# A change to a kernel

A Trainium2 kernel in raw Bass for eight cores. Each change is traced through the code before it is run; then its result is given, and at the end why.

## The inputs

From the reference program:

~~~python
D_MODEL = 1024
BATCH = 8
SEQ = 8192
DEPTH = 1
DEC_BATCH = 8
DEC_SEQ = 2048
PAST_LEN = 128
GRID_W = 64
POOL_WIDTH = D_MODEL // 2
POOL_GROUPS = 4
POOL_GROUP_W = POOL_WIDTH // POOL_GROUPS
POOL_WINDOWS = (2, 4, 8, 16)
NA_HEADS = 8
NA_HEAD_DIM = 64
NA_WIDTH = NA_HEADS * NA_HEAD_DIM
NA_ROWS_MAX = 8
NA_COLS = 16
NA_KEY_COLS = 2 * NA_COLS
N_COL_BLOCKS = GRID_W // NA_COLS
D_FF = 4 * D_MODEL
N_BRANCH = 2
IN_WIDTH = POOL_WIDTH + 3 * NA_WIDTH + N_BRANCH * D_MODEL
RMS_EPS = 1e-6
NEG_INF = -1e30
kernel_name = "hybrid_pool_natten_encoder"
def setup_inputs(seed: int = 0) -> dict:
    key = jax.random.key(seed)
    ks = jax.random.split(key, 16)
    f32 = jnp.float32
    nrm = lambda k, shape, s: jax.random.normal(k, shape, f32) * s
    return {
        "x_prompt": nrm(ks[0], (BATCH, SEQ, D_MODEL), 1.0),
        "x_sample": nrm(ks[1], (DEC_BATCH, DEC_SEQ, D_MODEL), 1.0),
        "norm_mix": 1.0 + nrm(ks[2], (DEPTH, D_MODEL), 0.02),
        "w_in": nrm(ks[3], (DEPTH, D_MODEL, IN_WIDTH), D_MODEL ** -0.5),
        "b_gate": nrm(ks[4], (DEPTH, N_BRANCH * D_MODEL), 0.1),
        "w_pool_grp": nrm(ks[5], (DEPTH, POOL_GROUPS, POOL_GROUP_W, POOL_GROUP_W), POOL_GROUP_W ** -0.5),
        "pool_scale": 1.0 + nrm(ks[6], (DEPTH, POOL_WIDTH), 0.02),
        "w_pool_proj": nrm(ks[7], (DEPTH, POOL_WIDTH, D_MODEL), POOL_WIDTH ** -0.5),
        "rpb": nrm(ks[8], (DEPTH, NA_HEADS, 2 * NA_ROWS_MAX - 1, 2 * NA_COLS - 1), 0.1),
        "w_na_proj": nrm(ks[9], (DEPTH, NA_WIDTH, D_MODEL), NA_WIDTH ** -0.5),
        "w_out": nrm(ks[10], (DEPTH, D_MODEL, D_MODEL), D_MODEL ** -0.5),
        "norm_mlp": 1.0 + nrm(ks[11], (DEPTH, D_MODEL), 0.02),
        "w_ff1": nrm(ks[12], (DEPTH, D_MODEL, D_FF), D_MODEL ** -0.5),
        "w_ff2": nrm(ks[13], (DEPTH, D_FF, D_MODEL), D_FF ** -0.5),
        "norm_final": 1.0 + nrm(ks[14], (D_MODEL,), 0.02),
    }
~~~

## The kernel

This version passes the check below. Parts that the changes do not touch are left out, as marked.

~~~python
import contextlib
import numpy as np
import concourse.bass as bass
import concourse.mybir as mybir
from concourse.bass_utils import run_bass_kernel_spmd
F32 = mybir.dt.float32
BF16 = mybir.dt.bfloat16
ALU = mybir.AluOpType
AF = mybir.ActivationFunctionType
D = 1024
NB = 5
EPS = 1e-6
POOL_W = (2, 4, 8, 16)
BK, BV, BP, BQ = 0, 1, 2, 3
BG = (4, 5, 6, 7)
BPP, BNP = 8, 9
BWO = (10, 11)
NBLK = 28
class Prog:
    def __init__(self, nc):
        self.nc = nc
        self.stack = contextlib.ExitStack()
        self.eng = {}
        self.nsem = 0
        for name in ("pe", "act", "dve", "pool", "sp"):
            self.eng[name] = dict(ops=[], sem=self.new_sem("e_" + name), tick=0, known={}, snap=None)
# ... lines 27 to 32 left out
    def sb(self, name, shape, dtype):
        return self.stack.enter_context(self.nc.sbuf_tensor(name, shape, dtype))
    def op(self, eng, fn, reads=(), writes=(), dsem=None):
# ... lines 36 to 38 left out
        def need(tok):
# ... lines 40 to 43 left out
            if eng == "pe" and s is E["sem"]:
# ... lines 45 to 66 left out
        if dsem is None:
# ... lines 68 to 70 left out
        else:
            if dsem not in self.dsems:
                self.dsems[dsem] = [self.new_sem("d_" + dsem), 0]
            ds = self.dsems[dsem]
# ... lines 75 to 77 left out
        E["ops"].append(([(s, v) for (s, v, c) in waits.values()], fn, tok[0], amount))
# ... lines 79 to 85 left out
    def fence(self, eng, keys):
        E = self.eng[eng]
        known = E["known"]
        waits = {}
        for k in keys:
            toks = [self.lastw.get(k)] + list(self.readers.get(k, {}).values())
            for tok in toks:
                if tok is None:
                    continue
                s_, v, clk = tok
                sid = id(s_)
# ... lines 97 to 100 left out
        for sid, (s_, v, clk) in waits.items():
# ... lines 102 to 105 left out
                        known[k2] = v2
        if waits:
            E["snap"] = None
        E["ops"].append(([(s_, v) for (s_, v, c) in waits.values()], (lambda e: None), None, 0))
    def replay(self, name, e):
        for waits, fn, sem, amount in self.eng[name]["ops"]:
            for (s, v) in waits:
                e.wait_ge(s, v)
# ... lines 114 to 143 stand in the diff
    m = np.zeros((128, 4, 6, 128), np.float32)
    p = np.arange(128)[:, None]
    qr, qc = np.arange(128)[None, :] // 16, np.arange(128)[None, :] % 16
    for v in range(6):
        if VAR_OFF[v] == 2:
            kr, kc = p % 64 // 8, p // 64 * 8 + p % 8
        else:
            kr, kc = p // 16, p % 16
        cv = (kc >= qc, kc < qc, kc >= np.minimum(qc, 8), (kc >= 8) & (kc < qc + 8),
              (kc < 8) & (kc >= qc - 8), kc < np.maximum(qc, 8))[v]
        rows = (kr >= qr, kr < qr, kr < np.maximum(qr, 4), kr >= np.minimum(qr, 4))
        for k, rv in enumerate(rows):
            m[:, k, v, :] = rv & cv
    return m
def build_nc(seq_lens):
    nc = bass.Bass("TRN2", target_bir_lowering=False, dynamic_dma_scratch_size=4096)
    P = Prog(nc)
    NS_OF = [S // 512 for S in seq_lens]
    NS = sum(NS_OF)
    J = NS * 4
    dram = {}
    def din(name, shape):
        dram[name] = nc.dram_tensor(name, list(shape), F32, kind="ExternalInput").ap()
        return dram[name]
    xin, yout = [], []
    for i, S in enumerate(seq_lens):
        xin.append(din("x%d" % i, (S, D)))
    for i, S in enumerate(seq_lens):
        yout.append(nc.dram_tensor("y%d" % i, [S, D], F32, kind="ExternalOutput").ap())
    norm_mix = din("norm_mix", (D,))
    w_in = din("w_in", (D, 4096))
    b_gate = din("b_gate", (128, 16))
    w_grp = din("w_pool_grp", (4, 128, 128))
    pool_scale = din("pool_scale", (128, 4))
    w_pp = din("w_pool_proj", (512, D))
    rpb = din("rpb", (8, 15, 31))
    w_np = din("w_na_proj", (512, D))
    w_out = din("w_out", (D, D))
    norm_mlp = din("norm_mlp", (D,))
    w_ff1 = din("w_ff1", (D, 4096))
# ... lines 184 to 197 stand in the diff
    g2b = P.sb("g2b", [128, D], F32)
    nfb = P.sb("nfb", [128, D], F32)
    bgT = P.sb("bgT", [128, 16], F32)
    hbT = P.sb("hbT", [128, 16], F32)
    psT = P.sb("psT", [128, 4], F32)
    nhalf = P.sb("nhalf", [128, 1], F32)
    ssq = P.sb("ssq", [128, 8], F32)
    var = P.sb("var", [128, 8], F32)
    rstd = P.sb("rstd", [128, 8], F32)
    rec = P.sb("rec", [128, 2, 8], F32)
    xa = P.sb("xa", [128, 2, D], F32)
    xs = P.sb("xs", [128, 2, D], BF16)
# ... lines 210 to 216 stand in the diff
    oT = arena[:, 8192:10240].rearrange("p (c t) -> p c t", c=4)
    pooledT = arena[:, 10240:12288].rearrange("p (c t) -> p c t", c=4)
    HID = ["hid%d" % c for c in range(16)]
    HID_M = HID[0:8]
    xn2T = P.sb("xn2T", [128, 8, 512], BF16)
    gsc = P.sb("gsc", [128, 3072], F32)
    tg = gsc[:, 0:2048].rearrange("p (a b t) -> p a b t", a=2, b=2)
    ug = gsc[:, 2048:3072].rearrange("p (a t) -> p a t", a=2)
    rl = P.sb("rl", [128, 2, 512], F32)
    NPT = 4
    pt_ctr = [0]
    pTs = P.sb("pTs", [128, NPT, 1024], BF16)
    vst = P.sb("vst", [128, 4, 8, 65], BF16)
    otok = P.sb("otok", [128, 2, 512], BF16)
    xr = P.sb("xr", [128, 4, D], F32)
    wring = P.sb("wring", [128, NB, 4096], BF16)
    psum = P.stack.enter_context(nc.psum_tensor("psum", [128, 4096], F32))
    bank_ctr = [0]
    reserved = set()
    def nbank():
        while True:
            b = bank_ctr[0] % 8
            bank_ctr[0] += 1
            if b not in reserved:
                return b
    def pb(b, lo=0, hi=512):
        return psum[:, b * 512 + lo: b * 512 + hi]
    def pb16(b, n):
        return psum[:, b * 512: b * 512 + n // 2].bitcast(BF16)
    def cast(dst, src, key):
        P.op("pool", lambda e: e.dma_start(out=dst, in_=src, max_dma_last_dim=8192), writes=[key], dsem=key)
    def cast_block(dst, b, wkey):
        for (vf, src) in block_srcs(b):
            P.op("pool", lambda e, vf=vf, src=src: e.dma_start(out=vf(dst), in_=src, max_dma_last_dim=8192),
                 writes=[wkey], dsem=wkey)
    def keep_block(src, b, wkey):
        P.op("act", lambda e: e.dma_start(out=wbs[b], in_=src), reads=[wkey], writes=["wbs%d" % b], dsem="s_" + wkey)
    def kview(w, r0, c0, ncol=512):
        return w[r0:r0 + 1024, c0:c0 + ncol].rearrange("(kc p) n -> p kc n", p=128)
    def block_srcs(b):
        v8 = lambda t: t.rearrange("p (kc n) -> p kc n", kc=8)
        if b in (BK, BV, BP, BQ):
            return [(v8, kview(w_in, 0, {BK: 1024, BV: 1536, BP: 0, BQ: 512}[b]))]
        if b in BG:
            bi = BG.index(b)
            out = []
            for br in range(2):
                c0 = 2048 + br * 1024 + 2 * bi * 128
                out.append((lambda t, br=br: t.rearrange("p (kc br n) -> p kc br n", kc=8, br=2)[:, :, br, :],
                            kview(w_in, 0, c0, 256)))
            return out
        if b in (BPP, BNP):
            w = w_pp if b == BPP else w_np
            return [(lambda t: t.rearrange("p (kc n) -> p kc n", kc=4), w.rearrange("(kc p) n -> p kc n", p=128))]
        if b in BWO:
            return [(v8, kview(w_out, 0, BWO.index(b) * 512))]
        half, r = (b - 12) // 8, (b - 12) % 8
        if r < 4:
            return [(v8, kview(w_ff1, 0, (half * 4 + r) * 512))]
        ch, kg = (r - 4) // 2, (r - 4) % 2
        return [(v8, kview(w_ff2, (half * 2 + kg) * 1024, ch * 512))]
    def load(dst, src, key, slow=False):
        P.op("sp", lambda e: e.dma_start(out=dst, in_=src, allow_slow_non_contiguous=slow), writes=[key], dsem=key)
    XR4 = ["xr0", "xr1", "xr2", "xr3"]
# ... lines 281 to 287 stand in the diff
    EXPB = ["ex%d" % lo for lo in range(0, 128, 16)] + ["ey%d" % lo for lo in range(0, 128, 8)]
    def t_raw():
        rsrc = bass.AP(tensor=rpb.tensor, offset=14 * 31, ap=[[15 * 31, 8], [-31, 15], [1, 31]])
        P.op("sp", lambda e: e.dma_start(out=raw[0:120, 0:31], in_=rsrc), writes=["xr3"], dsem="rawrpb")
    def t_pad():
        for i0, i1 in ((0, 4), (19, 24)):
            w = (i1 - i0) * 16
            dst = bass.AP(tensor=bexp.tensor, offset=i0 * 16, ap=[[3 * 384, 128], [384, 3], [1, w]])
            P.op("sp", lambda e, dst=dst, w=w: e.dma_start(
                out=dst, in_=vst[:].rearrange("p t h d -> p (t h d)")[:, 0:3 * w].rearrange("p (j n) -> p j n", j=3)),
                reads=VST, writes=["bexz%d" % i0], dsem="bexz%d" % i0)
# ... lines 299 to 309 left out
        for o, off in enumerate(OFFS):
            src = bass.AP(tensor=pz.tensor, offset=pz.offset + 32 - off, ap=[pz.ap[0], [-1, 16], [1, 16]])
            P.op("dve", lambda e, o=o, src=src: e.tensor_copy(
                out=bq[:, o * 256:(o + 1) * 256].rearrange("p (c q) -> p c q", c=16), in_=src),
                reads=["rawp"], writes=["bq"])
        for h in range(8):
            for o0, no in ((0, 2), (2, 1)):
                off = h * 2 * 6144 if o0 == 0 else (16 + h) * 6144
                dst = bass.AP(tensor=bexp.tensor, offset=off + 4 * 16, ap=[[16, 15], [384, 16 * no], [1, 16]])
                P.op("sp", lambda e, h=h, dst=dst, o0=o0, no=no: e.dma_start(
                    out=dst, in_=raw[h * 15:(h + 1) * 15, 128:512].bitcast(BF16)[:, o0 * 256:(o0 + no) * 256].rearrange(
                        "p (c q) -> p c q", q=16)),
                    reads=["bq", "xr3"], writes=["bexw%d_%d" % (h, o0)], dsem="bexw")
    def t_gather():
        for h0, nh, q, key in ((0, 16, 16, "ex"), (16, 8, 8, "ey")):
            for half in range(128 // q // 8):
                for kr in range(8):
                    lo = half * 64 + kr * q
                    src = bass.AP(tensor=bexp.tensor, offset=h0 * 6144 + (7 - kr) * 16 + half * 8 * 384,
                                  ap=[[384, q], [6144, nh], [1, 256]])
                    P.op("sp", lambda e, src=src, lo=lo, q=q, h0=h0, nh=nh: e.dma_start(
                        out=expb[lo:lo + q, h0:h0 + nh], in_=src),
                        reads=BEXW, writes=[key + str(lo)], dsem="exb")
    def ex_view(o, rb):
        lo = (1 - rb) * 128
        if o == 2:
            return expb[:, 16:24, lo:lo + 128]
        return expb[:, 0:16, :].rearrange("p (h o) q -> p h o q", o=2)[:, :, o, lo:lo + 128]
    def t_kind(k):
        rb = (0, 1, 1, 0)[k]
        if k in (0, 2):
            dst, keys = tab[:, rb], ["tab%d" % rb]
        else:
            dst = arena[:, 0:6144].rearrange("p (v h q) -> p v h q", v=6, h=8)
            keys = HID
        for v in range(6):
# ... lines 346 to 352 stand in the diff
    def tab_set(first, last):
        want = {(0, 0): None if first else (3 if last else 0), (0, 1): 3 if last else 0,
                (1, 0): 2 if first else 1, (1, 1): None if last else (2 if first else 1)}
        todo = []
        for rb in range(2):
            new = [hf for hf in range(2) if tab_now[(rb, hf)] != want[(rb, hf)]]
            for hf in new:
# ... lines 360 to 366 left out
        for zero in (True, False):
            for rb, k, lo, n, v0, v1 in todo:
# ... lines 369 to 371 left out
                dst = tab[lo:lo + n, rb, v0:v1].rearrange("p v h q -> p (v h q)")
                if k is None:
                    P.op("dve", lambda e, dst=dst: e.memset(dst.bitcast(F32), 0.0), writes=[key])
                else:
                    P.op("sp", lambda e, dst=dst, k=k, lo=lo, n=n, v0=v0, v1=v1: e.dma_start(
                        out=dst, in_=tabd[k, lo:lo + n, v0 * 1024:v1 * 1024]),
                        reads=["tabd%d" % k], writes=[key], dsem=key)
    TABK = ["tab0", "tab1"]
    stage_of = [(i, ls) for i in range(len(seq_lens)) for ls in range(NS_OF[i])]
# ... lines 381 to 388 stand in the diff
    for n_ in range(16):
        keep_at[12 + n_] = 1 if n_ % 3 == 0 else 2
    uses = {}
    ws = dict(nload=0, nuse=0, free=list(range(NB)), slot_of={})
    def ws_fill(most=NB):
        while ws["free"] and most > 0 and ws["nload"] < len(order):
            i = ws["nload"]
            ws["nload"] += 1
            b = order[i]
            slot = ws["free"].pop(0)
            most -= 1
            ws["slot_of"][i] = slot
            if order[:i].count(b) <= keep_at[b] and b != BPP or b == BPP:
                cast_block(wring[:, slot, :], b, "wr%d" % slot)
            else:
                P.op("sp", lambda e, slot=slot, b=b: e.dma_start(out=wring[:, slot, :], in_=wbs[b]),
                     reads=["wbs%d" % b], writes=["wr%d" % slot], dsem="wl%d" % slot)
    def ws_acquire(b):
        i = ws["nuse"]
        assert order[i] == b, (i, order[i], b)
        assert i < ws["nload"], "weight block not prefetched"
        ws["nuse"] += 1
        slot = ws["slot_of"].pop(i)
        uses[b] = uses.get(b, 0) + 1
        if b != BPP and uses[b] - 1 == keep_at[b]:
            keep_block(wring[:, slot, :], b, "wr%d" % slot)
        return slot, "wr%d" % slot
    def ws_release(slot):
        ws["free"].append(slot)
        ws_fill()
    def wk8(slot):
        return wring[:, slot, :].rearrange("p (kc n) -> p kc n", kc=8)
# ... lines 421 to 423 left out
    def evac_copy(out, in_, reads, writes, eng=None):
        if eng is None:
            eng = "act" if evac_ctr[0] % 2 == 0 else "dve"
            evac_ctr[0] += 1
        if eng == "act":
            P.op("act", lambda e: e.copy(out=out, in_=in_), reads=reads, writes=writes)
        else:
            P.op("dve", lambda e: e.tensor_copy(out=out, in_=in_), reads=reads, writes=writes)
# ... lines 432 to 450 left out
        def f(e):
            ins = None
            for c in range(8):
                ins = e.transpose(out=pb16(b, 1024)[:, c * 128:(c + 1) * 128], in_=xsv[:, c * 128:(c + 1) * 128],
                                  identity=ident[:])
            return ins
# ... lines 457 to 459 left out
    def tile_rows(ap_list, j):
        i, ls = stage_of[j // 4]
        jl = ls * 4 + j % 4
        return ap_list[i][jl * 128:(jl + 1) * 128, :]
    def a_load(j):
        sl = j % 2
        P.op("sp", lambda e: e.dma_start(out=xa[:, sl, :], in_=tile_rows(xin, j)),
             writes=["xa%d" % sl], dsem="xa%d" % sl)
    def a_norm(j):
        sl = j % 2
        norm_prep(xa[:, sl, :], "xa%d" % sl, sl, g1b, "g1b", sl)
    def a_tr(j):
        us = (j // 2 + 1) % 4
        norm_tr(j % 2, xnT, ["xnT%d" % us], us * 256 + (j % 2) * 128)
    def blk_keys(blk):
        return ["xnT%d" % ((2 * blk) % 4), "xnT%d" % ((2 * blk + 1) % 4)]
    def k_back(blks, between=None):
        slot, wkey = ws_acquire(BK)
        W = wk8(slot)
        for blk in blks:
            if between is not None and blk != blks[0]:
                between()
            base = (2 * blk) % 4 * 256
            ks = blk % 2
            for c in range(4):
                b = nbank()
                def f(e, c=c, b=b, base=base):
                    ins = None
                    for k in range(8):
                        ins = e.matmul(out=pb(b), lhsT=W[:, k, c * 128:(c + 1) * 128], rhs=xnT[:, k, base:base + 512],
                                       start=(k == 0), stop=(k == 7))
                    return ins
                P.op("pe", f, reads=[wkey] + blk_keys(blk), writes=["ps%d" % b])
                pv = pb(b).rearrange("p (r c) -> p r c", c=64)
                evac_copy(kT[:, c, ks, 1:4, :].rearrange("p b (r q) -> p b r q", q=16),
                          pv[:, :, 8:56].rearrange("p r (b q) -> p b r q", q=16),
                          reads=["ps%d" % b], writes=["kT%d" % ks])
                evac_copy(kT[:, c, ks, 0, :].rearrange("p (a r q) -> p r a q", a=2, q=8),
# ... lines 498 to 537 stand in the diff
            def f(e, b=b, col=col):
                ins = None
                for k in range(8):
                    ins = e.matmul(out=pb(b), lhsT=xnT[:, k, col:col + 128], rhs=W[:, k, :],
# ... lines 542 to 548 stand in the diff
        pslot = pt_ctr[0] % NPT
        pt_ctr[0] += 1
        def scores():
            def f(e):
                ins = None
                for rb, lr, ks, cb in blocks:
                    ins = e.matmul(out=pb(pair + rb, lr * 256, lr * 256 + 256), lhsT=kT[:, m, ks, cb, :],
                                   rhs=qbd[:, m, g, :, :], start=True, stop=True)
                return ins
            P.op("pe", f, reads=["qbd%d_0" % m, "qbd%d_1" % m, "kT0", "kT1"],
                 writes=["ps%d" % pair, "ps%d" % (pair + 1)])
            P.op("act", lambda e: e.activation(out=pTs[:, pslot, :], in_=psum[:, pair * 512:pair * 512 + 1024],
                                               func=AF.Exp, scale=0.125),
                 reads=["ps%d" % pair, "ps%d" % (pair + 1)], writes=["pTs%d" % pslot])
            pv_ = pTs[:, pslot, :].rearrange("p (r v x) -> p r v x", r=2, v=2)
            P.op("dve", lambda e: e.tensor_tensor(
                out=pv_, in0=pv_, in1=tab[:, :, v0:v0 + 2, 2 * m:2 * m + 2, :].rearrange("p r v h q -> p r v (h q)"),
                op=ALU.mult), reads=["pTs%d" % pslot] + TABK, writes=["pTs%d" % pslot])
        def values():
            for hh in range(2):
# ... lines 569 to 571 left out
                def fpv(e, h=h, hh=hh, bo=bo, ocol=ocol):
                    ins = None
                    for i, (rb, lr, ks, cb) in enumerate(blocks):
                        base = rb * 512 + lr * 256 + hh * 128
# ... lines 576 to 609 left out
    def att_plan(s, gap, lag, pairs):
        plan = {}
        for i, (g, m) in enumerate(ATT):
# ... lines 613 to 615 left out
            plan.setdefault(t, []).append(va)
            if m == 3:
                plan[t].append(lambda g=g: att_norm(g))
                plan.setdefault(t + max(lag, 1), []).append(lambda g=g: att_tr(g))
        return plan
    def q_proj(s):
        u0 = (2 * s + 1) % 4
        slot, wkey = ws_acquire(BQ)
        W = wk8(slot)
        for c in range(4):
            b = nbank()
            def f(e, c=c, b=b, W=W):
                ins = None
                for k in range(8):
                    ins = e.matmul(out=pb2(b), lhsT=W[:, k, c * 128:(c + 1) * 128], rhs=xn(u0, k),
                                   start=(k == 0), stop=(k == 7))
                return ins
            P.op("pe", f, reads=[wkey, "xnT%d" % u0, "xnT%d" % ((u0 + 1) % 4)], writes=["ps%d" % b])
            for hh in range(2):
                evac_copy(qbd[hh * 64:(hh + 1) * 64, c, :, hh, :].rearrange("p g (r q) -> p g r q", q=16),
                          pb(b)[hh * 64:(hh + 1) * 64, :].rearrange("p (r g q) -> p g r q", g=4, q=16),
                          reads=["ps%d" % b], writes=["qbd%d_%d" % (c, hh)])
        ws_release(slot)
    def xn(u0, k):
        a0 = xnT[:, k, u0 * 256:u0 * 256 + 256]
        return bass.AP(tensor=a0.tensor, offset=a0.offset, ap=[a0.ap[0], [256 if u0 < 3 else -768, 2], [1, 256]])
    def pb2(b):
# ... lines 643 to 671 stand in the diff
                 writes=["xr%d" % tl], dsem="xr%d" % tl)
    xn2f = xn2T[:].rearrange("p c t -> p (c t)")
    def load_pp():
        P.op("sp", lambda e: e.dma_start(out=xn2f, in_=wbs[BPP]), reads=["wbs%d" % BPP], writes=["xn2T"], dsem="ppx")
    fin_pending = []
    g_hooks = {}
    def stage_g(s):
        u0 = (2 * s + 1) % 4
        xnkeys = ["xnT%d" % u0, "xnT%d" % ((u0 + 1) % 4)]
        nxt = [jj for jj in range(4 * s + 6, 4 * s + 10) if jj < J]
        gslot, gkey = ws_acquire(BG[0])
        npslot, npkey = ws_acquire(BNP)
        WPP, WNP = xn2f.rearrange("p (kc n) -> p kc n", kc=4), wk4(npslot)
        for bi in range(4):
            if bi > 0:
                gslot, gkey = ws_acquire(BG[bi])
            WG = wk8(gslot)
            for i in range(2):
                m = 2 * bi + i
                gb_ = m % 2
                for br in range(2):
                    b = nbank()
                    col0 = br * 256 + i * 128
                    def fg(e, b=b, col0=col0, WG=WG):
                        ins = None
                        for k in range(8):
                            ins = e.matmul(out=pb2(b), lhsT=WG[:, k, col0:col0 + 128], rhs=xn(u0, k),
# ... lines 699 to 712 left out
                    src = pooledT if br == 0 else oT
# ... lines 714 to 724 left out
                P.op("dve", lambda e, m=m: e.tensor_tensor(out=mT[:, m, :], in0=ug[:, 0, :],
                                                           in1=ug[:, 1, :], op=ALU.add),
# ... lines 727 to 729 left out
            ws_release(gslot)
            if bi == 0:
                for jj in nxt[0:2]:
                    a_norm(jj)
                for jj in nxt[2:4]:
                    a_load(jj)
            if bi == 1:
                x_res(s)
                if s + 1 < NS:
                    nls = stage_of[s + 1][1]
                    tab_set(nls == 0, nls == NS_OF[stage_of[s + 1][0]] - 1)
                for jj in nxt[0:2]:
                    a_tr(jj)
                for jj in nxt[2:3]:
                    a_norm(jj)
            if bi == 2:
                for jj in nxt[3:4]:
                    a_norm(jj)
        ws_release(npslot)
    def stage_mid(s):
        nxt = [jj for jj in range(4 * s + 6, 4 * s + 10) if jj < J]
        def n_prep(tl):
            norm_prep(xr[:, tl, :], "xr%d" % tl, 2 + tl, g2b, "g2b", tl % 2)
# ... lines 753 to 760 stand in the diff
                W, wkey = wk8(so[hf][0]), so[hf][1]
                b = nbank()
                def fo(e, b=b, tl=tl, W=W):
                    ins = None
                    for k in range(8):
                        ins = e.matmul(out=pb(b), lhsT=mT[:, k, tl * 128:(tl + 1) * 128], rhs=W[:, k, :],
                                       start=(k == 0), stop=(k == 7))
                    return ins
                P.op("pe", fo, reads=[wkey] + HID_M, writes=["ps%d" % b])
                xv = xr[:, tl, hf * 512:(hf + 1) * 512]
                P.op("dve", lambda e, b=b, xv=xv: e.scalar_tensor_tensor(out=xv, in0=pb(b), scalar=0.5, in1=xv,
                                                                         op0=ALU.mult, op1=ALU.add),
                     reads=["ps%d" % b, "xr%d" % tl], writes=["xr%d" % tl])
            if tl == 0:
                for jj in nxt[2:4]:
                    a_tr(jj)
            if tl < 2:
                n_prep(tl)
# ... lines 779 to 785 stand in the diff
        n_prep(3)
        if s + 2 <= NS:
# ... lines 788 to 794 stand in the diff
        n_tr(3)
        if s + 1 < NS:
            q_proj(s + 1)
            pooling(s + 1)
    def stage_ff(s):
        plan = {}
        if s + 1 < NS:
# ... lines 802 to 808 left out
        for half in range(2):
            for fb in range(4):
                slot, wkey = ws_acquire(12 + half * 8 + fb)
                W = wk8(slot)
                for c4 in range(4):
                    step()
                    b = nbank()
                    hc = fb * 4 + c4
                    def f1(e, b=b, c4=c4, W=W):
                        ins = None
                        for k in range(8):
                            ins = e.matmul(out=pb(b), lhsT=W[:, k, c4 * 128:(c4 + 1) * 128], rhs=xn2T[:, k, :],
# ... lines 821 to 835 left out
            for ch in range(2):
                sl2 = [ws_acquire(16 + half * 8 + ch * 2 + kg) for kg in range(2)]
                for tl in range(4):
                    b = nbank()
                    for kg in range(2):
                        step()
                        W, wkey = wk8(sl2[kg][0]), sl2[kg][1]
# ... lines 843 to 870 left out
    def final_out(s, tl):
# ... lines 872 to 876 left out
        P.op("sp", lambda e: e.dma_start(out=tile_rows(yout, j), in_=xr[:, tl, :]),
             reads=["xr%d" % tl], writes=["yout%d" % tl], dsem="yo%d" % tl)
# ... lines 879 to 882 left out
    def x_load(j):
        P.op("sp", lambda e: e.dma_start(out=xp[j], in_=tile_rows(xin, j)), writes=[XPK[j]], dsem=XPK[j])
    P.op("dve", lambda e: e.memset(nhalf[:], -0.5), writes=["nhalf"])
    P.op("dve", lambda e: e.memset(vst[:].rearrange("p t h d -> p (t h d)"), 0.0), writes=VST)
    t_raw()
    x_load(0)
    load(g1b[:], norm_mix.partition_broadcast(128), "g1b")
    for j in range(1, 6):
        x_load(j)
    cast(ident[:], c_ident, "ident")
    ws_fill(1)
    for c0 in (0, J * 128 + 256):
        P.op("sp", lambda e, c0=c0: e.dma_start(out=vd[c0:c0 + 256, :].rearrange("(t p) n -> p t n", p=128),
                                                in_=vst[:, 0:2].rearrange("p t h d -> p t (h d)")),
             reads=VST, writes=["vd%d" % (0 if c0 == 0 else NS)], dsem="vz%d" % c0)
    t_pad()
    P.op("dve", lambda e: e.memset(xnT[:, :, 0:256], 0.0), writes=["xnT0"])
    def p_norm(j):
        norm_prep(xp[j], XPK[j], j % 2, g1b, "g1b", j % 2)
    wgn = otok[:].rearrange("p a b -> p (a b)")[:, 0:512].rearrange("p (g d) -> p g d", g=4)
    wgt = otok[:].rearrange("p a b -> p (a b)")[:, 512:1024].rearrange("p (g c) -> p g c", g=4)
    WGN, WGT = ["otok0_0", "otok0_1"], ["otok1_0", "otok1_1"]
    p_norm(0)
    p_norm(1)
    ws_fill(1)
    a_tr(0)
# ... lines 909 to 925 stand in the diff
        P.op("pool", lambda e: e.dma_start(out=wgn, in_=w_grp.rearrange("g c d -> c g d"), max_dma_last_dim=8192), writes=WGN, dsem="wgn")
        a_tr(4)
# ... lines 928 to 937 stand in the diff
    t_kind(2)
    q_proj(0)
    P.op("dve", lambda e: e.tensor_scalar(out=hbT[:], in0=bgT[:], scalar1=0.5, scalar2=None, op0=ALU.mult),
         reads=["bgT"], writes=["hbT"])
    bt = nbank()
    def fwt(e):
        ins = None
        for g in range(4):
            ins = e.transpose(out=pb16(bt, 512)[:, g * 128:(g + 1) * 128], in_=wgn[:, g, :], identity=ident[:])
        return ins
# ... lines 948 to 954 stand in the diff
    P.fence("dve", ["xp2", "xp3"])
    for g in range(4):
        for ch in range(2):
            b = nbank()
            P.op("pe", lambda e, g=g, ch=ch, b=b, W=wk4(slot): e.matmul(
                out=pb(b), lhsT=wgt[:, g, :], rhs=W[:, g, ch * 512:(ch + 1) * 512], start=True, stop=True),
                reads=WGT + [wkey], writes=["ps%d" % b])
            evac_copy(xn2f[:, g * 1024 + ch * 512:g * 1024 + (ch + 1) * 512], pb(b), reads=["ps%d" % b], writes=["xn2T"])
    ws_release(slot)
# ... lines 964 to 974 left out
    load(g2b[:], norm_mlp.partition_broadcast(128), "g2b")
    load(nfb[:], norm_final.partition_broadcast(128), "nfb")
    for j in (6, 7):
        a_load(j)
    for s in range(NS):
# ... lines 980 to 982 left out
    assert ws["nuse"] == len(order), (ws["nuse"], len(order))
    P.op("sp", lambda e: None, reads=["yout%d" % t for t in range(4)])
    with nc.Block() as block:
# ... lines 986 to 996 left out
            P.replay("pool", e)
        @block.sync
        def _(e):
            P.replay("sp", e)
    P.stack.close()
    return nc
_CONSTS = None
# ... lines 1004 to 1010 stand in the diff
    maps = []
    for xs_ in xs_list:
        m = dict(c)
        for i, x in enumerate(xs_):
            m["x%d" % i] = np.ascontiguousarray(x, dtype=np.float32)
        m.update(weights)
        maps.append(m)
    return maps
def prep_weights(norm_mix, w_in, b_gate, w_pool_grp, pool_scale, w_pool_proj, rpb, w_na_proj, w_out, norm_mlp,
                 w_ff1, w_ff2, norm_final):
    f = lambda a: np.ascontiguousarray(np.asarray(a, dtype=np.float32))
    return dict(norm_mix=f(norm_mix[0]), w_in=f(w_in[0]), b_gate=f(np.asarray(b_gate[0]).reshape(16, 128).T), w_pool_grp=f(w_pool_grp[0]),
                pool_scale=f(np.asarray(pool_scale[0]).reshape(4, 128).T), w_pool_proj=f(w_pool_proj[0]), rpb=f(rpb[0]), w_na_proj=f(w_na_proj[0]),
                w_out=f(w_out[0]), norm_mlp=f(norm_mlp[0]), w_ff1=f(w_ff1[0]), w_ff2=f(w_ff2[0]),
                norm_final=f(norm_final))
def kernel(x_prompt, x_sample, norm_mix, w_in, b_gate, w_pool_grp, pool_scale, w_pool_proj, rpb, w_na_proj, w_out,
           norm_mlp, w_ff1, w_ff2, norm_final):
    x_prompt = np.asarray(x_prompt)
    x_sample = np.asarray(x_sample)
# ... lines 1030 to 1039 left out
~~~

## The check

Each version is built for the chip and then run in the instruction-level simulator with its race detector on. The run must end, and the outputs must be finite and agree with the reference within bounds. A version can fail by a data race, a semaphore race, a deadlock, NaN or inf, wrong values, a read of memory that it has not written, or a refusal by the build. The simulator fills memory that was never written with NaN and refuses most reads of bytes that still belong to an earlier tile.

## Change 1, to the kernel above

~~~diff
--- before.py
+++ after.py
@@ -114,30 +114,13 @@
             ins = fn(e)
             if ins is not None:
                 ins.then_inc(sem, amount)
-def _pool_mats():
-    A = np.zeros((128, 20, 128), np.float32)
-    for g, w in enumerate(POOL_W):
-        h = w // 2
-        for tl in range(128):
-            for off in range(-h, h):
-                src = tl + off
-                val = 1.0 / w
-                if src < 0:
-                    A[128 + src, g * 5 + 0, tl] += val
-                elif src >= 128:
-                    A[src - 128, g * 5 + 2, tl] += val
-                else:
-                    A[src, g * 5 + 1, tl] += val
-            A[tl, g * 5 + 1, tl] -= 1.0
-            lo, hi = max(tl - h, 0), tl + h
-            for src in range(lo, min(hi, 128)):
-                A[src, g * 5 + 3, tl] += 1.0 / (hi - lo)
-            A[tl, g * 5 + 3, tl] -= 1.0
-            lo, hi = tl - h, min(tl + h, 128)
-            for src in range(max(lo, 0), hi):
-                A[src, g * 5 + 4, tl] += 1.0 / (hi - lo)
-            A[tl, g * 5 + 4, tl] -= 1.0
-    return A
+def _pool_fac():
+    f = np.ones((3, 2, 8), np.float32)
+    for g, w in enumerate(POOL_W[1:]):
+        for i in range(8):
+            f[g, 0, i] = w / min(w, i + w // 2)
+            f[g, 1, i] = w / min(w, 8 - i + w // 2)
+    return np.ascontiguousarray(np.broadcast_to(f, (128, 3, 2, 8)))
 VAR_OFF = (0, 1, 0, 2, 2, 1)
 OFFS = (-8, 8, 0)
 def _table_masks():
@@ -184,14 +167,14 @@
     w_ff2 = din("w_ff2", (4096, D))
     norm_final = din("norm_final", (D,))
     c_ident = din("c_ident", (128, 128))
-    c_amat = din("c_amat", (128, 20, 128))
+    c_fac = din("c_fac", (128, 3, 2, 8))
     c_mask = din("c_mask", (128, 4, 6, 128))
     wbs = nc.dram_tensor("wbs", [NBLK + 1, 128, 4096], BF16, kind="Internal").ap()
     bexp = nc.dram_tensor("bexp", [24, 16, 24, 16], BF16, kind="Internal").ap()
     vd = nc.dram_tensor("vd", [J * 128 + 512, 520], BF16, kind="Internal").ap()
     tabd = nc.dram_tensor("tabd", [4, 128, 6144], BF16, kind="Internal").ap()
     ident = P.sb("ident", [128, 128], BF16)
-    amat = P.sb("amat", [128, 20, 128], BF16)
+    pfac = P.sb("pfac", [128, 3, 2, 8], F32)
     tab = P.sb("tab", [128, 2, 6, 8, 128], BF16)
     qbd = P.sb("qbd", [128, 4, 4, 2, 128], BF16)
     g1b = P.sb("g1b", [128, D], F32)
@@ -210,7 +193,7 @@
     xnT = P.sb("xnT", [128, 8, 1024], BF16)
     kT = P.sb("kT", [128, 4, 2, 4, 128], BF16)
     vtok = P.sb("vtok", [128, 2, 4, 8, 65], BF16)
-    ptok = P.sb("ptok", [128, 8, 512], BF16)
+    pTb = P.sb("pTb", [128, 4, 1040], BF16)
     arena = P.sb("arena", [128, 12288], BF16)
     hidT = arena[:, 0:8192].rearrange("p (c t) -> p c t", c=16)
     mT = arena[:, 0:4096].rearrange("p (c t) -> p c t", c=8)
@@ -281,7 +264,9 @@
     GSC = ["tg0_0", "tg0_1", "tg1_0", "tg1_1", "ug0", "ug1"]
     HIDK = HID + ["oT", "pooledT"]
     VST = ["vst%d" % c for c in range(4)]
-    masks = gsc[:, 0:1536].bitcast(BF16).rearrange("p (k v q) -> p k v q", k=4, v=6)
+    xaf = xa[:].rearrange("p a b -> p (a b)")
+    masks = xaf[:, 0:1536].bitcast(BF16).rearrange("p (k v q) -> p k v q", k=4, v=6)
+    XA = ["xa0", "xa1"]
     expb = xr[:].rearrange("p a b -> p (a b)")[:, 0:3072].bitcast(BF16).rearrange("p (h q) -> p h q", h=24)
     raw = xr[:, 3, :]
     BEXW = ["bexw%d_%d" % (h, o) for h in range(8) for o in (0, 2)] + ["bexz0", "bexz19"]
@@ -346,7 +331,7 @@
             P.op("dve", lambda e, v=v: e.tensor_tensor(
                 out=dst[:, v], in0=ex_view(VAR_OFF[v], rb),
                 in1=masks[:, k, v, :].unsqueeze(1).broadcast_to([128, 8, 128]), op=ALU.mult),
-                reads=EXPB + XR4 + GSC + ["masks"], writes=keys)
+                reads=EXPB + XR4 + XA, writes=keys)
         P.op("sp", lambda e: e.dma_start(out=tabd[k], in_=dst.rearrange("p v h q -> p (v h q)")),
              reads=keys, writes=["tabd%d" % k], dsem="tabd%d" % k)
     tab_now = {(0, 0): 0, (0, 1): 0, (1, 0): 2, (1, 1): 2}
@@ -381,8 +366,8 @@
     order = [BK, BV, BP, BQ, BPP]
     for s_ in range(NS):
         nx = 4 * s_ + 6 < J
-        order += [BG[0], BNP, BG[1], BG[2], BG[3]] + ([BP] if nx else []) + [BWO[0], BWO[1]]
-        order += ([BV] if nx else []) + ([BK] if s_ + 2 <= NS else []) + ([BQ] if s_ + 1 < NS else [])
+        order += [BG[0], BNP, BG[1], BG[2], BG[3]] + ([BV] if nx else []) + [BWO[0], BWO[1]]
+        order += ([BK] if s_ + 2 <= NS else []) + ([BP] if nx else []) + ([BQ] if s_ + 1 < NS else [])
         for half in range(2):
             order += [12 + half * 8 + i for i in range(8)]
     keep_at = {b: 0 for b in range(NBLK)}
@@ -498,40 +483,8 @@
                           pv.rearrange("p r (a q) -> p r a q", q=8)[:, :, 0:8:7, :],
                           reads=["ps%d" % b], writes=["kT%d" % ks])
         ws_release(slot)
-    def v_back(groups):
-        slot, wkey = ws_acquire(BV)
-        W = wk8(slot)
-        for tiles in groups:
-            for i, j in enumerate(tiles):
-                us = (j // 2 + 1) % 4
-                col = us * 256 + (j % 2) * 128
-                b = nbank()
-                def f(e, b=b, col=col):
-                    ins = None
-                    for k in range(8):
-                        ins = e.matmul(out=pb(b), lhsT=xnT[:, k, col:col + 128], rhs=W[:, k, :],
-                                       start=(k == 0), stop=(k == 7))
-                    return ins
-                P.op("pe", f, reads=[wkey, "xnT%d" % us], writes=["ps%d" % b])
-                evac_copy(vst[:, i, :, 0:64], pb(b).rearrange("p (h d) -> p h d", h=8),
-                          reads=["ps%d" % b], writes=["vst%d" % i])
-            r0 = 256 + tiles[0] * 128
-            n = len(tiles)
-            P.op("sp", lambda e, r0=r0, n=n: e.dma_start(
-                out=vd[r0:r0 + n * 128, :].rearrange("(t p) n -> p t n", p=128),
-                in_=vst[:, 0:n].rearrange("p t h d -> p t (h d)")),
-                reads=VST[0:n], writes=["vd%d" % ((tiles[-1] + 2) // 4)], dsem="vd%d" % ((tiles[-1] + 2) // 4 % 2))
-        ws_release(slot)
-    def v_gather(blk):
-        ks = blk % 2
-        for cb in range(4):
-            for lo, n, q, c0 in ([(0, 128, 16, cb * 16 - 8)] if cb else [(0, 64, 8, 0), (64, 64, 8, 56)]):
-                src = bass.AP(tensor=vd.tensor, offset=(blk * 512 + c0) * 520, ap=[[64 * 520, 8], [520, q], [1, 520]])
-                P.op("sp", lambda e, cb=cb, lo=lo, n=n, src=src: e.dma_start(
-                    out=vtok[lo:lo + n, ks, cb].rearrange("p h d -> p (h d)"), in_=src),
-                    reads=["vd%d" % blk] + (["vd0"] if blk == 0 else []), writes=["vtok%d_%d" % (ks, cb)], dsem="vt%d_%d" % (ks, cb))
-    def p_part(W, wkey, tiles):
-        for j in tiles:
+    def v_part(W, wkey, tiles, i0):
+        for i, j in enumerate(tiles):
             us = (j // 2 + 1) % 4
             col = us * 256 + (j % 2) * 128
             b = nbank()
@@ -542,7 +495,48 @@
                                    start=(k == 0), stop=(k == 7))
                 return ins
             P.op("pe", f, reads=[wkey, "xnT%d" % us], writes=["ps%d" % b])
-            evac_copy(ptok[:, j % 8, :], pb(b), reads=["ps%d" % b], writes=["ptok%d" % (j % 8)])
+            evac_copy(vst[:, i0 + i, :, 0:64], pb(b).rearrange("p (h d) -> p h d", h=8),
+                      reads=["ps%d" % b], writes=["vst%d" % (i0 + i)])
+    def v_store(tiles):
+        r0 = 256 + tiles[0] * 128
+        n = len(tiles)
+        P.op("sp", lambda e: e.dma_start(
+            out=vd[r0:r0 + n * 128, :].rearrange("(t p) n -> p t n", p=128),
+            in_=vst[:, 0:n].rearrange("p t h d -> p t (h d)")),
+            reads=VST[0:n], writes=["vd%d" % ((tiles[-1] + 2) // 4)], dsem="vd%d" % ((tiles[-1] + 2) // 4 % 2))
+    def v_gather(blk):
+        ks = blk % 2
+        for cb in range(4):
+            for lo, n, q, c0 in ([(0, 128, 16, cb * 16 - 8)] if cb else [(0, 64, 8, 0), (64, 64, 8, 56)]):
+                src = bass.AP(tensor=vd.tensor, offset=(blk * 512 + c0) * 520, ap=[[64 * 520, 8], [520, q], [1, 520]])
+                P.op("sp", lambda e, cb=cb, lo=lo, n=n, src=src: e.dma_start(
+                    out=vtok[lo:lo + n, ks, cb].rearrange("p h d -> p (h d)"), in_=src),
+                    reads=["vd%d" % blk] + (["vd0"] if blk == 0 else []), writes=["vtok%d_%d" % (ks, cb)], dsem="vt%d_%d" % (ks, cb))
+    PK = ["pTb%d" % u for u in range(4)] + ["pTbL", "pTbR"]
+    def p_back(W, wkey, u, nu):
+        base = (u + 1) % 4 * 256
+        sl = u % 4
+        n = nu * 256
+        for c in range(4):
+            b = nbank()
+            def f(e, c=c, b=b):
+                ins = None
+                for k in range(8):
+                    ins = e.matmul(out=pb(b, 0, n), lhsT=W[:, k, c * 128:(c + 1) * 128], rhs=xnT[:, k, base:base + n],
+                                   start=(k == 0), stop=(k == 7))
+                return ins
+            P.op("pe", f, reads=[wkey] + ["xnT%d" % ((u + i + 1) % 4) for i in range(nu)], writes=["ps%d" % b])
+            if nu == 2 and sl == 3:
+                d0 = pTb[:, c, 776:1032]
+                dst = bass.AP(tensor=d0.tensor, offset=d0.offset, ap=[d0.ap[0], [-768, 2], [1, 256]])
+                l0 = pTb[:, c, 0:8]
+                pads = bass.AP(tensor=l0.tensor, offset=l0.offset, ap=[l0.ap[0], [1032, 2], [1, 8]])
+                evac_copy(dst, pb2(b), reads=["ps%d" % b], writes=["pTb3", "pTb0"])
+                evac_copy(pads, pb(b, 248, 264).rearrange("p (a t) -> p a t", a=2), reads=["ps%d" % b],
+                          writes=["pTbL", "pTbR"])
+            else:
+                evac_copy(pTb[:, c, 8 + sl * 256:8 + sl * 256 + n], pb(b, 0, n), reads=["ps%d" % b],
+                          writes=["pTb%d" % (sl + i) for i in range(nu)])
     def att_unit(s, g, m, pair):
         blocks = [(rb, lr, (s + rb) % 2, (g + lr) % 4) for rb in range(2) for lr in range(2)]
         v0 = (4, 0, 0, 2)[g]
@@ -643,29 +637,43 @@
         return pb(b).rearrange("p (a t) -> p a t", a=2)
     def pooling(s):
         seq, ls = stage_of[s]
-        JL = NS_OF[seq] * 4
-        for tl in range(4):
-            j = 4 * s + tl
-            jl = 4 * ls + tl
-            b = nbank()
-            def fp(e, j=j, jl=jl, b=b):
-                ins = None
-                for g in range(4):
-                    srcs = []
-                    if jl > 0:
-                        srcs.append((j - 1, g * 5 + 0))
-                    srcs.append((j, g * 5 + (3 if jl == 0 else (4 if jl == JL - 1 else 1))))
-                    if jl < JL - 1:
-                        srcs.append((j + 1, g * 5 + 2))
-                    for si, (c, v) in enumerate(srcs):
-                        ins = e.matmul(out=pb(b, g * 128, (g + 1) * 128),
-                                       lhsT=ptok[:, c % 8, g * 128:(g + 1) * 128], rhs=amat[:, v, :],
-                                       start=(si == 0), stop=(si == len(srcs) - 1))
-                return ins
-            pkeys = ["ptok%d" % (c % 8) for c in (j - 1, j, j + 1) if 0 <= c - j + jl < JL]
-            P.op("pe", fp, reads=pkeys + ["amat"], writes=["ps%d" % b])
-            evac_copy(pooledT[:, :, tl * 128:(tl + 1) * 128], pb(b).rearrange("p (g t) -> p g t", g=4),
-                      reads=["ps%d" % b], writes=["pooledT"])
+        first, last = ls == 0, ls == NS_OF[seq] - 1
+        w0 = 8 + s % 2 * 512
+        if s % 2 == 0:
+            win = ["pTb0", "pTb1", "pTbL", "pTb2"]
+        else:
+            win = ["pTb2", "pTb3", "pTb1", "pTbR"]
+        if first:
+            assert s % 2 == 0
+            P.op("dve", lambda e: e.memset(pTb[:, :, 0:8], 0.0), writes=["pTbL"])
+        if last:
+            assert s % 2 == 1
+            P.op("dve", lambda e: e.memset(pTb[:, :, 1032:1040], 0.0), writes=["pTbR"])
+        sm = gsc[:, 0:1578].rearrange("p (g t) -> p g t", g=3)
+        def p(g0, g1, off, n):
+            return pTb[:, g0:g1, w0 + off:w0 + off + n]
+        P.op("pool", lambda e: e.tensor_tensor(out=sm, in0=p(1, 4, -8, 526), in1=p(1, 4, -7, 526), op=ALU.add),
+             reads=win, writes=GSC)
+        for i, d in enumerate((2, 4, 8)):
+            n = (524, 520, 512)[i]
+            P.op("pool", lambda e, i=i, d=d, n=n: e.tensor_tensor(out=sm[:, i:3, 0:n], in0=sm[:, i:3, 0:n],
+                                                                in1=sm[:, i:3, d:d + n], op=ALU.add),
+                 reads=GSC, writes=GSC)
+        P.op("dve", lambda e: e.tensor_tensor(out=pooledT[:, 0, :], in0=pTb[:, 0, w0 - 1:w0 + 511],
+                                              in1=pTb[:, 0, w0:w0 + 512], op=ALU.subtract),
+             reads=win, writes=["pooledT"])
+        if first:
+            P.op("dve", lambda e: e.memset(pooledT[:, 0, 0:1], 0.0), writes=["pooledT"])
+        for g in range(1, 4):
+            c0 = (0, 6, 4, 0)[g]
+            for edge, at in ((0, c0), (1, c0 + 504)):
+                if (first, last)[edge]:
+                    P.op("dve", lambda e, g=g, edge=edge, at=at: e.tensor_tensor(
+                        out=sm[:, g - 1, at:at + 8], in0=sm[:, g - 1, at:at + 8], in1=pfac[:, g - 1, edge, :],
+                        op=ALU.mult), reads=GSC + ["pfac"], writes=GSC)
+            P.op("dve", lambda e, g=g, c0=c0: e.scalar_tensor_tensor(
+                out=pooledT[:, g, :], in0=pTb[:, g, w0:w0 + 512], scalar=-float(POOL_W[g]), in1=sm[:, g - 1, c0:c0 + 512],
+                op0=ALU.mult, op1=ALU.add), reads=win + GSC, writes=["pooledT"])
     def x_res(s):
         for tl in range(4):
             P.op("sp", lambda e, tl=tl: e.dma_start(out=xr[:, tl, :], in_=tile_rows(xin, 4 * s + tl)),
@@ -753,8 +761,8 @@
         def n_tr(tl):
             norm_tr(tl % 2, xn2T, ["xn2T"], tl * 128)
         if nxt:
-            pslot, pkey = ws_acquire(BP)
-            p_part(wk8(pslot), pkey, nxt[0:2])
+            vslot, vkey = ws_acquire(BV)
+            v_part(wk8(vslot), vkey, nxt[0:2], 0)
         so = [ws_acquire(BWO[hf]) for hf in range(2)]
         for tl in range(4):
             for hf in range(2):
@@ -779,7 +787,10 @@
         for sl, _ in so:
             ws_release(sl)
         if nxt:
-            v_back([nxt])
+            if nxt[2:4]:
+                v_part(wk8(vslot), vkey, nxt[2:4], 2)
+            ws_release(vslot)
+            v_store(nxt)
         n_tr(0)
         n_prep(2)
         n_tr(1)
@@ -788,7 +799,8 @@
             k_back([s + 2])
         n_tr(2)
         if nxt:
-            p_part(wk8(pslot), pkey, nxt[2:4])
+            pslot, pkey = ws_acquire(BP)
+            p_back(wk8(pslot), pkey, 2 * s + 3, len(nxt) // 2)
             ws_release(pslot)
         if s + 2 <= NS:
             v_gather(s + 2)
@@ -909,17 +921,18 @@
     p_norm(2)
     a_tr(1)
     p_norm(3)
-    cast(gsc[:, 0:1536].bitcast(BF16), c_mask.rearrange("p k v q -> p (k v q)"), "masks")
+    P.op("pool", lambda e: e.dma_start(out=xaf[:, 0:1536].bitcast(BF16), in_=c_mask.rearrange("p k v q -> p (k v q)"),
+                                       max_dma_last_dim=8192), writes=XA, dsem="masks")
     ws_fill(1)
     t_gather()
     load(psT[:], pool_scale, "psT")
     load(bgT[:], b_gate, "bgT")
+    load(pfac[:], c_fac, "pfac")
     def rest():
         a_tr(2)
         p_norm(4)
         a_tr(3)
         p_norm(5)
-        cast(amat[:], c_amat, "amat")
         P.op("dve", lambda e: e.memset(qbd[:].rearrange("p a b c d -> p (a b c d)"), 0.0),
              writes=["qbd%d_%d" % (c, hh) for c in range(4) for hh in range(2)])
         ws_fill(1)
@@ -928,10 +941,15 @@
         a_tr(5)
     k_back([0, 1], rest)
     P.op("dve", lambda e: e.memset(vst[:, :, :, 64:65], 1.0), writes=VST)
-    v_back([[0, 1], [2, 3, 4, 5]])
+    slot, wkey = ws_acquire(BV)
+    for tiles in ([0, 1], [2, 3, 4, 5]):
+        v_part(wk8(slot), wkey, tiles, 0)
+        v_store(tiles)
+    ws_release(slot)
     t_kind(0)
     slot, wkey = ws_acquire(BP)
-    p_part(wk8(slot), wkey, range(6))
+    p_back(wk8(slot), wkey, 0, 1)
+    p_back(wk8(slot), wkey, 1, 2)
     ws_release(slot)
     v_gather(0)
     v_gather(1)
@@ -948,7 +966,8 @@
     P.op("pe", fwt, reads=WGN + ["ident"], writes=["ps%d" % bt])
     for g in range(4):
         P.op("dve", lambda e, g=g: e.tensor_scalar(out=wgt[:, g, :], in0=pb16(bt, 512)[:, g * 128:(g + 1) * 128],
-                                                   scalar1=psT[:, g:g + 1], scalar2=None, op0=ALU.mult),
+                                                   scalar1=psT[:, g:g + 1], scalar2=1.0 / POOL_W[g],
+                                                   op0=ALU.mult, op1=ALU.mult),
              reads=["ps%d" % bt, "psT"], writes=WGT)
     slot, wkey = ws_acquire(BPP)
     P.fence("act", ["xp2", "xp3", "xp4", "xp5"])
@@ -1004,7 +1023,7 @@
 def _consts():
     global _CONSTS
     if _CONSTS is None:
-        _CONSTS = dict(c_ident=np.eye(128, dtype=np.float32), c_amat=_pool_mats(), c_mask=_table_masks())
+        _CONSTS = dict(c_ident=np.eye(128, dtype=np.float32), c_fac=_pool_fac(), c_mask=_table_masks())
     return _CONSTS
 def make_in_maps(xs_list, weights):
     c = _consts()
~~~

### Trace

1. Hunks in order.
- `_pool_fac` replaces `_pool_mats`; `c_fac` and `pfac` [128,3,2,8] F32 replace `c_amat` and `amat`.
- `pTb` [128,4,1040] BF16 replaces `ptok`.
- `masks` moves from `gsc` to `xa`; `t_kind` reads `XA`.
- `order`: BV and BP trade places around BWO and BK.
- `v_back` splits into `v_part` and `v_store`; `p_back` writes channel-major `pTb` with two pads (keys `pTb0..3`, `pTbL`, `pTbR`).
- `pooling` becomes Pool adds in `gsc[:, 0:1578]` and DVE finishing into `pooledT`.
- `stage_mid`: V early, P late.
- Prologue: mask DMA into `xa` (dsem `masks`), `pfac` load, new V and P calls, `wgt` scaled by `1/POOL_W[g]`; constants.

2. Space. Removed per partition: 5120 + 8192 bytes. Added: 192 + 8320 bytes. The total falls by 4800.

3. Does the ring order match the acquires? `stage_mid` acquires BV, BWO0, BWO1, then BK (`s + 2 <= NS`), BP (`nxt`), BQ. `order` lists BV, BWO0, BWO1, BK, BP, BQ under the same conditions (`nx = 4*s_+6 < J`). After `stage_g` the five slots hold BV, BWO0, BWO1, BK, BP; BQ is fetched on the first BWO release. The prologue still acquires BK, BV, BP, BQ, BPP. Both asserts in `ws_acquire` hold.

4. V path. With NS_OF = [16, 4], NS = 20, J = 80. `nxt[0:2]` is transposed in `stage_g` at `bi == 1`, before `v_part(..., 0)`. `nxt[2:4]` is transposed at `tl == 0`, before `v_part(..., 2)`. Writes name `vst%d`, and `v_store` reads `VST[0:n]`, so the next stage's evacuation follows the store. At s = 18, `nxt` = [78, 79]: the second `v_part` is skipped, n = 2, key `vd20`. Rows, keys and dsem formulas equal those of the removed `v_back`.

5. `p_back` by hand. Unit u is 256 tokens, sits in `xnT` slot (u+1)%4 (from `a_tr`), and goes to `pTb` column 8 + (u%4)·256.
- u=0, nu=1: base 256, columns 8:264.
- u=1, nu=2: base 512:1024, columns 264:776, keys `pTb1`, `pTb2`.
- s=0, u=3: base 0:512; step −768 puts unit 3 at 776 and unit 4 at 8. PSUM 248:256 (tail of unit 3) goes to 0:8; 256:264 (head of unit 4) goes to 1032:1040.
- s=1, u=5: base 512, columns 264:776.
- s=18, u=39, nu=1: the else branch, base 0, columns 776:1032.
No base + n passes 1024, and every step stays inside the 4160-element row. `f` binds c and b by default and closes over W, base and n per call.

6. Does each window find its data? `pooling(s+1)` follows `p_back` in `stage_mid(s)`. Reads span w0−8 to w0+518.
- s=1, w0=520: 512:1039, which is the tail of unit 1, units 2 and 3, and `pTbR` holding unit 4.
- s=2, w0=8: 0:527, which is `pTbL` (unit 3), units 4, 5, and the head of unit 6.
- s=15 (last): the memset zeroes `pTbR` after the pad copy, under the same key.
- s=16 (first): `pTbL` is zeroed.
- s=19: `pTbR` is stale from u=35 and is zeroed first.
- s=0: `pTbL` is written by the memset before its first read; the call of `pooling(0)` is among the lines left out.
The parity asserts hold for 0, 16 and 15, 19. Both `win` lists name every region read, so a later `p_back` write waits for these readers.

7. Arithmetic. First add: sm[i] = p[i−8] + p[i−7], i < 526. With d=2, n=524, reads reach 525; sm[i] covers i−8..i−5; w=4 needs t−2..t+1, so i = t+6 and c0 = 6. With d=4, n=520, reads reach 523; w=8 needs t−4..t+3, so c0 = 4. With d=8, n=512, reads reach 519; w=16 gives c0 = 0. Only computed columns are read. The removed matrix used `range(-h, h)`, the same window. The output is sum − w·p, and `wgt` carries 1/w, an exact power of two. Group 0 gives (p[t−1] − p[t])/2, and 0 at the first token, as the memset sets. Edge counts are min(w, i+h) at the start and min(w, 8−i+h) at token 504+i; for w=16, i=7 that is 9, tokens t−8..t. The factors are right.

8. Is the shifted in-place Pool add sound? `in1` starts d elements above `out`, so an ascending stream reads each element before it is overwritten. The Trainium skill, "VectorE: DVE Perf Modes", warns of such overlap for single-source DVE operations in two-port mode; these are two-input Pool instructions. For overlap within one Pool instruction the Trainium skill does not say. All operands use partitions 0–127 alike, so no core reads another core's rows. This stays a small residual risk.

9. Ordering around `gsc`. Every Pool add and the edge multiplies declare `GSC`; the final DVE operation reads `win + GSC`. `GSC` lists the `tg` and `ug` keys, and columns 0:1578 lie inside `tg`, so `stage_g` is chained both ways. The DVE chain multiply, then `scalar_tensor_tensor`, is a same-engine read after write. The printed exemption in `need` is `eng == "pe" and s is E["sem"]`; the remainder of `op` is left out. `pooledT` keeps its key.

10. Masks in `xa`. The DMA covers 1536 floats, all of slot 0 and half of slot 1, and declares `writes=XA`. It is issued after `p_norm(0)` to `p_norm(3)`. `t_kind` reads `XA`; `a_load(6)` and `a_load(7)` write `xa0` and `xa1` and so wait for those readers. The definition of `xp` and `XPK` is left out; the fences name only `xp2` to `xp5`. The cast runs on the Pool queue, where a dtype cast is legal. `pfac` is loaded under `pfac` and read under it.

11. PSUM. In the wrap branch two `evac_copy` calls read bank b, and the counter alternates them between ACT and DVE. The Trainium skill, "PSUM — Partial Sum Buffer", counts two engines reading one bank and quadrant as a collision, even on disjoint columns. Both calls declare `reads=["ps%d" % b]` and write different keys. Whether `op` serialises readers of a `ps` key is decided in left-out lines. `k_back` and its two copies per bank have the same shape and were checked with the race detector on, which is evidence but not a closing line. The point remains open with low weight.

12. Legality and removed waits. Pool touches SBUF only. Matmul outputs are 256 or 512 fp32 columns with `start=(k == 0)`. Odd BF16 offsets such as `w0 - 1` are element aligned. The removed pooling matmuls took with them only waits on `amat`, `ptok` and their banks. Every wait points to an earlier recorded operation, so no cycle forms.

13. Weighing. No fault is certain. Possible ones, in rank: the double read of one bank (step 11), the overlapped Pool add (step 8), and the placement of `xp` (step 10). The riskiest new access that the printed lines decide is the reuse of `pTb` slots and pads across stages, closed by `reads=win` against `writes=["pTb3", "pTb0"]` and `writes=["pTbL", "pTbR"]`. The forecast is that the version passes.

Verdict before the run: it passes the check (chance of passing: 80 in 100).

### Result

The version failed with a data race.

~~~text
PsumBankConflict: PSUM bank conflict (core 0): DVE READ(psum) and the earlier Activation READ(psum) both use PSUM bank 6, partitions 0-31, and nothing orders them: the earlier instruction is Activation instruction #98 and engine DVE is only synchronized with Activation instructions through #96.
Prior Instruction I-26317 : ACT TensorCopy out=[dt.bfloat16@pTb_set:[[4160, 128], [1032, 2], [1, 8]]] in=[dt.float32@psum_set+3320:[[4096, 128], [1, 16]]]  update:S[e_act]++1
Current Instruction I-32110 : DVE TensorCopy out=[dt.bfloat16@pTb_set+776:[[4160, 128], [-768, 2], [1, 256]]] in=[dt.float32@psum_set+3072:[[4096, 128], [1, 512]]]  update:S[e_dve]++1
~~~

## Trying a fix

Step 11 found this: on bank 6, Activation #98 is the pad copy at 3320 = 6·512 + 248, and I-32110 is the DVE copy into column 776. Both need one engine. The pair in `k_back` shares a `kT` write key; the pair in `q_proj` reads different quadrants.

~~~diff
--- before.py
+++ after.py
@@ -532,7 +532,7 @@
                 l0 = pTb[:, c, 0:8]
                 pads = bass.AP(tensor=l0.tensor, offset=l0.offset, ap=[l0.ap[0], [1032, 2], [1, 8]])
-                evac_copy(dst, pb2(b), reads=["ps%d" % b], writes=["pTb3", "pTb0"])
+                evac_copy(dst, pb2(b), reads=["ps%d" % b], writes=["pTb3", "pTb0"], eng="dve")
                 evac_copy(pads, pb(b, 248, 264).rearrange("p (a t) -> p a t", a=2), reads=["ps%d" % b],
-                          writes=["pTbL", "pTbR"])
+                          writes=["pTbL", "pTbR"], eng="dve")
             else:
                 evac_copy(pTb[:, c, 8 + sl * 256:8 + sl * 256 + n], pb(b, 0, n), reads=["ps%d" % b],
~~~

Both reads of the bank now stand in the DVE queue, so no second engine reads it. The counter `evac_ctr` skips two steps per bank, which leaves every other copy on its former engine. Space and keys stay the same. What remains is a fault hidden behind the early stop, such as the overlapped Pool adds or a later reuse of `gsc`; the hand recount of the windows and factors found none. Chance of passing: 86 in 100.

The patched version passed the check.

The pass confirms that the two reads of one bank were the fault and that no second one lay behind it for this check; the patched version was not run on a chip. The patch cures it. It gives up the split of the wrap branch's copies over ACT and DVE, since all eight of a call now run on DVE. "Both need one engine" is too strong: any wait that orders the two reads would do. A shared write key should bring one, as the `k_back` pair, which passed, suggests; the lines of `op` that would make that wait are left out. The printed lines show no other place to mend.

## Why change 1 failed

The deciding rule comes from the Trainium skill, "PSUM — Partial Sum Buffer": two engines must not access one bank and quadrant at once, even when both only read. Before the change `p_part` emptied each bank with a single `evac_copy`, so no second reader existed. On a chip the run would be harmed when the reads overlap: the skill gives status 1004 and mostly wrong read data (not run).

The trace in hindsight. Step 11 found the pair and then discounted it: "`k_back` and its two copies per bank have the same shape and were checked with the race detector on". The shape is not the same. Both `k_back` copies print `writes=["kT%d" % ks]`, one shared key, whereas step 11 itself notes that the new copies "write different keys". Comparing those key lists would have removed that evidence for safety, leaving two readers on alternating engines with no printed line ordering them. Step 13 ranked this first yet forecast a pass, and named the `pTb` slot reuse as the riskiest new access that the printed lines decide, although the double read had no closing line.

The counts in steps 2 and 4 to 7 hold on recount. The shifted in-place Pool add of step 8 and the mask placement of step 10 stand unchanged in the patched version; its pass settles nothing about the chip.

To carry over. When a change lets two engines access one PSUM bank, reads included, check that the accesses sit in different quadrants or that a wait orders them. Two copies through a helper that alternates ACT and DVE are such a case, unless both are kept on one engine. Before taking an older double copy as precedent, compare its write keys and partitions with the new one.
